# A change to a kernel

A Trainium2 kernel in raw Bass. Each change is traced through the code before it is run; then its result is given, and at the end why.

## The inputs

From the reference program:

~~~python
D_MODEL = 1024
BATCH = 1
SEQ = 256
DEPTH = 1
HEAD_DIM = 64
ATTN_HEADS = 8
ATTN_WIDTH = ATTN_HEADS * HEAD_DIM
ROPE_DIM = HEAD_DIM // 4
ROPE_THETA = 500000.0
DILATED_PATTERNS = ((128, 1), (512, 4), (2048, 16))
HG_HEADS = 4
HG_EXPAND = 128
HG_VDIM = 128
HG_KDIM = HG_HEADS * HG_EXPAND
HG_WIDTH = HG_HEADS * HG_VDIM
HG_CHUNK = 64
MIX_WIDTH = ATTN_WIDTH + HG_WIDTH
IN_SIZES = (ATTN_WIDTH, ATTN_WIDTH, ATTN_WIDTH, HG_KDIM, HG_KDIM, HG_WIDTH, HG_WIDTH)
IN_COLS = sum(IN_SIZES)
D_FF = 2816
EPS = 1e-6
NEG_INF = -1e30
DEPTH_2 = 2
CHUNK = 64
D_A = D_MODEL // 2
S5_H = 16
S5_G = D_A // S5_H
S5_P = 64
DT_MIN = 1e-3
DT_MAX = 1e-1
D_B = D_MODEL - D_A
POOL_WINDOWS = (2, 4, 8, 16)
POOL_GROUPS = len(POOL_WINDOWS)
POOL_C = D_B // POOL_GROUPS
SB_HEADS = 16
SB_HEAD_DIM = D_MODEL // SB_HEADS
SB_BLOCK = 128
N_EXPERTS = 16
N_EXPERT_GROUPS = 4
EXPERTS_PER_GROUP = N_EXPERTS // N_EXPERT_GROUPS
TOP_K = 2
D_EXPERT = 512
PLE_DIM = 256
LN_EPS = 1e-5
F32 = jnp.float32
def setup_inputs(seed=0):
    out = dict(first_inputs(seed))
    for name, value in second_inputs(seed + 1).items():
        if name != "x":
            out[name + "_2"] = value
    return out
def setup_inputs(seed=0):
    import zlib
    import numpy as np
    out = dict(_drawn_inputs(seed))
    spreads = {}
    factors = {'q_norm': 3.985,
     'k_norm': 4.227,
     's5_lambda_re_2': 64.0,
     's5_b_re_2': 3.438,
     'ffn2_norm': 3.438,
     's5_b_im_2': 6.584,
     's5_c_re_2': 2.778,
     's5_c_im_2': 3.234,
     'ln_ffn_g_2': 2.814,
     'ln_ffn_b_2': 2.954}
    for name, (base, spread) in spreads.items():
        noise = np.random.default_rng([zlib.crc32(name.encode()), seed]).standard_normal(out[name].shape)
        drawn = base * np.exp(spread * noise) if base else spread * noise
        out[name] = jnp.asarray(drawn.astype(out[name].dtype))
    for name, factor in factors.items():
        out[name] = (out[name] * factor).astype(out[name].dtype)
    return out
~~~

## The kernel

This version passes the check below. Parts that the changes do not touch are left out, as marked.

~~~python
from contextlib import ExitStack, nullcontext
import math
import numpy as np
import concourse.bass as bass
from concourse import mybir
from concourse.alu_op_type import AluOpType as ALU
F32 = mybir.dt.float32
I32 = mybir.dt.int32
F32R = mybir.dt.float32r
ACT = mybir.ActivationFunctionType
AX = mybir.AxisListType.X
T = 256
# ... lines 13 to 16 left out
SPLIT = 4
# ... lines 18 to 27 left out
    at, out = 0, {}
# ... lines 29 to 44 left out
    def mark(self, *key, by=1):
        self.line.n += by
        self.value[key] = self.line.n
        return self.line.sem, by
    def at(self, *key):
        return self.line.sem, self.value.get(key, 1)
# ... lines 51 to 63 left out
def build(nc, a):
    ctx = ExitStack()
    with ctx:
        base = -(-nc.sbuf_base // 512) * 512
        mem = [0]
        def place(name, at, cols, dt=F32):
# ... lines 70 to 108 left out
        banks = [ctx.enter_context(nc.psum_tensor(f"pb{i}", [128, 512], F32)) for i in range(8)]
# ... lines 110 to 115 left out
        def signal(name, on=None):
            return Signal(on or line(name))
# ... lines 118 to 123 left out
        ident = con("ident")
# ... lines 125 to 133 left out
        def mm(e, out, l, r, start, stop, **kw):
            return e.matmul(out, l, r, start=start, stop=stop, **kw)
# ... lines 136 to 141 left out
        plan, index, whole = [], {}, set()
# ... lines 143 to 226 left out
        def act_split(e, c, upto):
            for n in range(c.split, min(upto + 1, len(plan))):
                if n not in whole:
                    e.wait_ge(land[home[n]], landed[n])
                    if high_gone[n] >= 0:
                        e.wait_ge(*used.at(high_gone[n]))
                    e.copy(split_of(n)[0], raw_of(n)).then_inc(*high.mark(n))
                c.split = n + 1
        def dve_split(e, c, upto):
            for n in range(c.split, min(upto + 1, len(plan))):
                if n not in whole:
                    h, l = split_of(n)
                    e.wait_ge(*high.at(n))
                    e.tensor_tensor(l, raw_of(n), h.bitcast(F32), ALU.subtract).then_inc(*low.mark(n))
                c.split = n + 1
# ... lines 242 to 268 left out
        def dve_rms(e, c, key, add):
            for t in range(2):
                r = rs[:, t:t + 1]
                for h in range(2):
                    f = slice(h * 512, h * 512 + 512)
# ... lines 274 to 283 left out
                for h in range(2):
                    f = slice(h * 512, h * 512 + 512)
# ... lines 286 to 293 left out
        def pe_turn(e, key, src3, ready, between=None, into=(4, 5, 6, 7)):
            for t in range(2):
                if t and between:
                    between()
                for kp in range(4):
                    if kp % 2 == 0:
                        e.wait_ge(*ready(t, kp // 2))
                    for k in range(2):
                        i = e.transpose(banks[into[kp]][:, k * 256 + t * 128:k * 256 + t * 128 + 128],
                                        src3[:, t, (2 * kp + k) * 128:(2 * kp + k + 1) * 128], ident)
                    if t:
                        i.then_inc(*turned.mark(key, kp))
        def act_xt(e, key, weight, into=(4, 5, 6, 7)):
            for kp in range(4):
# ... lines 308 to 311 left out
                else:
                    for k in range(2):
                        i = 2 * kp + k
                        e.activation(XT3[0][:, i, :], P[:, k * 256:k * 256 + 256], ACT.Copy,
                                     scale=weight[:, i:i + 1]).then_inc(*xt_high.mark(key, kp, k))
        def dve_xt(e, key, weight, into=(4, 5, 6, 7)):
            for kp in range(4):
                P = banks[into[kp]]
                if weight is None:
                    k = slice(2 * kp, 2 * kp + 2)
# ... lines 322 to 343 left out
        def pe_finish(e, name, keys, lhs, n, ready=None, first=0):
# ... lines 345 to 348 left out
            for t, h, j in steps:
# ... lines 350 to 359 left out
                elif j == last:
                    i.then_inc(*acc_part.mark(name, t, h))
        class FFN:
            def __init__(self, key, tag, groups, lag, HT):
# ... lines 364 to 368 left out
                self.gated, self.low_part, self.summed = signal(tag + "gated"), signal(tag + "low_part", act), signal(tag + "summed", dve)
# ... lines 370 to 376 left out
        def pe_ffn(e, f):
            def up(n):
                blk, W = weights(e, (f.key, "w13", n), k=8)
                W = both(W, lambda x: x.rearrange("p k (c f) -> p k c f", c=2))
                for half in range(2):
# ... lines 382 to 390 left out
                    i.then_inc(*(used.mark(blk) if half else f.gated.mark(f.key, n)))
# ... lines 392 to 409 left out
        def act_ffn(e, c, f, aside):
            for g in range(f.groups):
                if g in aside:
                    aside[g]()
                for n in (2 * g, 2 * g + 1):
                    blk, s = index[f.key, "w13", n], n % 4 * 256
                    for half, dst in ((0, HS), (1, HF)):
                        e.wait_ge(*(used.at(blk) if half else f.gated.at(f.key, n)))
# ... lines 418 to 422 left out
                    e.activation(HS[:, s:s + 256], HS[:, s:s + 256], ACT.Silu).then_inc(*f.silu.mark(f.key, n))
# ... lines 424 to 427 left out
                    act_split(e, c, blk + SPLIT)
                if f.lag <= g < f.groups - 1:
                    act_split(e, c, index[f.key, "w2", g - f.lag] + SPLIT)
        def dve_ffn(e, c, f, aside):
            for g in range(f.groups):
                if g in aside:
                    aside[g]()
                for n in (2 * g, 2 * g + 1):
# ... lines 436 to 446 left out
                    dve_split(e, c, blk + SPLIT)
                if f.lag <= g < f.groups - 1:
                    dve_split(e, c, index[f.key, "w2", g - f.lag] + SPLIT)
# ... lines 450 to 466 left out
        def pe_proj(e, key, rhs3, P, fresh=None):
# ... lines 468 to 500 left out
        def act_constants(e):
            e.wait_ge(l_par, 16)
            e.copy(rwh[:, 0:128], par("rw"))
            e.activation(rwh[:, 128:240], par("rw", 0, 112), ACT.Copy, scale=0.0).then_inc(*rw_high.mark())
            e.wait_ge(l_con, 16)
            e.copy(identr, ident).then_inc(*ident_done.mark())
# ... lines 507 to 524 left out
            e.tensor_scalar(lb1, lbs, -1.0, 1.0, ALU.mult, ALU.add).then_inc(*lb_done.mark())
        carve = phase()
        F, Gt, G, E1, E2 = (carve(1024) for _ in range(5))
        qk = [carve(1024), carve(1024)]
        V, HI, SHG = carve(1024), carve(1024), carve(1024)
# ... lines 530 to 536 stand in the diff
        G16 = G.rearrange("p (c t) -> p c t", t=64)
        Gt16 = Gt.rearrange("p (c t) -> p c t", t=64)
        gl = G16[:, :, 63:64]
        dec = small(16)
        hss = [small(16), small(16)]
# ... lines 542 to 549 left out
        SHG3 = SHG.rearrange("p (t d) -> p t d", t=2)
        V3 = V.rearrange("p (t d) -> p t d", t=2)
# ... lines 552 to 556 left out
        prv = prev.rearrange("p (c h v) -> p c h v", c=3, h=4)
        hgm = con("hgm").bitcast(I32)
        qT = [x.rearrange("p (g t) -> p g t", g=4) for x in qkT]
        nbias = con("nbias")
        mix_act, mix_dve, mix_pool, mix_pe = line("mix_act"), line("mix_dve"), line("mix_pool"), line("mix_pe")
# ... lines 562 to 568 stand in the diff
        att_max, att_p, mix_low = signal("att_max", mix_dve), signal("att_p", mix_dve), signal("mix_low", mix_dve)
        zeroed, roped = signal("zeroed", mix_pool), signal("roped", mix_pool)
        rec_att, rec_state, rec_out, rec_turned = signal("rec_att", mix_pe), signal("rec_state", mix_pe), signal("rec_out", mix_pe), signal("rec_turned", mix_pe)
        qk_turned, att_z, p_turned, att_v = signal("qk_turned", mix_pe), signal("att_z", mix_pe), signal("p_turned", mix_pe), signal("att_v", mix_pe)
        last_tok = index[("w_tok", 4), 1]
        def pe_rec_head(e, h):
# ... lines 575 to 577 left out
            else:
                e.wait_ge(*tok_kept.at(3, h))
                e.wait_ge(*q_dec.at(1))
                e.wait_ge(*k_dec.at("state"))
            for t in range(2):
                s = slice(t * 128, t * 128 + 128)
                mm(e, P[:, s], E2h[:, h, s], E1h[:, h, s], True, True)
            for t in range(2):
                i = e.transpose(P[:, 256 + t * 128:384 + t * 128], Kst[:, h, t * 128:t * 128 + 128], ident)
            i.then_inc(*rec_att.mark(h))
        def pe_rec_state(e, c):
            P = banks[c % 2]
            e.wait_ge(*ks_kept.at(3))
            e.wait_ge(*tok_kept.at(3, 1))
            if c == 2:
                e.wait_ge(*state_0.at())
            r = slice((c % 2) * 64, (c % 2) * 64 + 64)
            for h in range(4):
                i = mm(e, P[:, h * 128:h * 128 + 128], ks8[r, 2 * h + c // 2, :],
                       HI3[r, c // 2, h * 128:h * 128 + 128], True, True)
            i.then_inc(*rec_state.mark(c))
        def pe_rec_out(e):
            for tt in range(2):
                P = banks[1 - tt]
                e.wait_ge(*state_n.at(2 if tt else 1))
                for h in range(4):
                    hv = slice(h * 128, h * 128 + 128)
                    mm(e, P[:, hv], att8[:, 2 * h + tt, :], HI3[:, tt, hv], h == 0, False, skip_group_check=True)
                for h in range(4):
                    hv = slice(h * 128, h * 128 + 128)
                    for c in (2 * tt, 2 * tt + 1):
                        if c:
                            i = mm(e, P[(c % 2) * 64:(c % 2) * 64 + 64, hv], E1h[:, h, c * 64:c * 64 + 64],
                                   prv[:, c - 1, h, :], False, c % 2 == 1, skip_group_check=True)
                i.then_inc(*rec_out.mark(tt))
        def pe_rec_turn(e):
            e.wait_ge(*rec_gated.at(1))
            for hp in range(2):
                P = banks[1 - hp]
                for k in range(2):
                    for t in range(2):
                        h = 2 * hp + k
                        i = e.transpose(P[:, k * 256 + t * 128:k * 256 + t * 128 + 128],
                                        XN3[:, t, h * 128:h * 128 + 128], ident)
# ... lines 622 to 624 left out
        def pe_qk_turn(e, i):
            q3 = qk[i].rearrange("p (t d) -> p t d", t=2)
            e.wait_ge(*roped.at(i, 1))
            for gp in range(2):
                e.wait_ge(*(qkt_kept.at(0, gp) if i else q_dec.at(1)))
                for k in range(2):
                    for t in range(2):
                        g = 2 * gp + k
# ... lines 633 to 665 stand in the diff
                blk, W = index[("w_tok", 4), half], both(split_of(index[("w_tok", 4), half]), lambda x: x.rearrange("p (k n) -> p k n", k=4))
                if n % 24 == 0:
                    e.wait_ge(*low.at(blk))
                if half == 0 and k == 0 and part == 0:
                    e.wait_ge(*qk_norm.at(1, t))
                i = mm(e, banks[6 + t][:, :], XT3[part == 2][:, 4 * half + k, t * 128:t * 128 + 128], W[part == 1][:, k, :],
                       half == 0 and k == 0 and part == 0, half == 1 and k == 3 and part == 2)
                if n % 24 == 23:
                    i.then_inc(*used.mark(blk))
                elif n == 35:
                    i.then_inc(*half_done.mark(("w_tok", 4)))
        def pe_mix(e):
# ... lines 678 to 681 left out
            pe_tok(e, ("w_tok", 0), 4, 5)
            pe_tok(e, ("w_tok", 1), 6, 7)
            e.wait_ge(*forget.at(1))
            pe_tok(e, ("w_tok", 3), 0, 1)
            e.wait_ge(*qk_norm.at(0, 1))
            pe_tok(e, ("w_tok", 2), 4, 5, between=lambda: (pe_rec_head(e, 0), pe_rec_head(e, 1), pe_qk_turn(e, 0)))
            pe_rec_head(e, 2)
            pe_rec_head(e, 3)
# ... lines 690 to 712 stand in the diff
            e.wait_ge(*mix_low.at("rec", 1))
            pe_finish(e, "w_out", [("w_out", 2), ("w_out", 3)], lambda k: both(XT3, lambda x: x[:, k, :]), 8, first=2)
        def act_mix(e, c):
            act_split(e, c, index["w_hf", 0] + SPLIT - 1)
            for g in range(2):
                e.wait_ge(*used.at(index["w_hf", g]))
                e.activation(F[:, g * 512:g * 512 + 512], banks[g][:, :], ACT.Sigmoid).then_inc(*forget.mark(g))
                act_split(e, c, index["w_hf", g] + SPLIT)
# ... lines 721 to 728 left out
            for g in range(2):
                act_split(e, c, index["w_hq", g] + SPLIT)
            for i in range(2):
                for half in range(2):
                    act_split(e, c, index[("w_tok", i), half] + SPLIT - 1 + (half == 0))
                for t in range(2):
                    tok_done(e, ("w_tok", i), t)
# ... lines 736 to 739 left out
            def kept(i, b, buf, func):
                for t in range(2):
                    tok_done(e, ("w_tok", i), t)
                    e.activation(buf[:, t * 512:t * 512 + 512], banks[b + t][:, :], func).then_inc(*tok_kept.mark(i, t))
            def turned_qk(i, scale):
                for gp in range(2):
                    e.wait_ge(*qk_turned.at(i, gp))
                    e.activation(qkT[i][:, gp * 512:gp * 512 + 512], turned_bank(i, gp)[:, :], ACT.Copy,
                                 scale=scale).then_inc(*qkt_kept.mark(i, gp))
            def exps(h):
                p = PB[h % NP]
                e.wait_ge(*att_max.at(h))
                e.activation(p[:, 0:128], p[:, 0:128], ACT.Exp, scale=-1.0, bias=nmax[:, 2 * h:2 * h + 1],
                             accum_out=aden[:, 2 * h:2 * h + 1])
                e.activation(p[:, 128:384], p[:, 128:384], ACT.Exp, scale=-1.0, bias=nmax[:, 2 * h + 1:2 * h + 2],
                             accum_out=aden[:, 2 * h + 1:2 * h + 2]).then_inc(*att_exp.mark(h))
            def turned_p(h):
                e.wait_ge(*p_turned.at(h))
                if h >= NP:
                    e.wait_ge(*att_v.at(h - NP))
                e.copy(PT[h % NP], banks[4 + h % 2][:, 0:384]).then_inc(*pt_kept.mark(h))
            def values(hp):
                e.wait_ge(*att_v.at(2 * hp + 1))
                e.copy(XT3[0][:, hp, :], banks[6 + hp % 2][:, 0:256]).then_inc(*mix_high.mark("pv", hp))
# ... lines 764 to 766 left out
            def squares(tt):
                e.wait_ge(*rec_out.at(tt))
                for h in range(4):
                    hv = slice(h * 128, h * 128 + 128)
                    i = e.activation(XN3[:, tt, hv], banks[1 - tt][:, hv], ACT.Square,
                                     accum_out=rss[:, 4 * tt + h:4 * tt + h + 1])
                i.then_inc(*rec_sq.mark(tt))
            def roots():
                e.wait_ge(*rec_mean.at())
                e.activation(rss, rss, ACT.Sqrt).then_inc(*rec_root.mark())
            def rec_xt():
                for hp in range(2):
                    e.wait_ge(*rec_turned.at(hp))
                    e.activation(XT3[0][:, 4 + 2 * hp:6 + 2 * hp, :], banks[1 - hp][:, :].rearrange("p (k t) -> p k t", k=2), ACT.Copy,
                                 scale=par("hgn")).then_inc(*mix_high.mark("rec", hp))
            act_split(e, c, index[("w_tok", 3), 0] + SPLIT)
            kept(3, 0, HI, ACT.Copy)
            act_split(e, c, index[("w_tok", 2), 0] + SPLIT)
            kept_head(0)
            kept_head(1)
            turned_qk(0, -0.125)
            kept(2, 4, V, ACT.Copy)
            kept_head(2)
            kept_head(3)
            turned_qk(1, 1.0)
# ... lines 792 to 814 stand in the diff
        def dve_mix(e, c):
            for g in range(2):
                dve_split(e, c, index["w_hf", g] + SPLIT)
            e.wait_ge(*lb_done.now())
            for h in range(4):
# ... lines 820 to 825 left out
            for h in range(4):
                sl = slice(h * 256, h * 256 + 256)
# ... lines 828 to 835 left out
            for g in range(2):
# ... lines 837 to 839 left out
                dve_split(e, c, index["w_hq", g] + SPLIT)
            for i in range(2):
                for half in range(2):
                    dve_split(e, c, index[("w_tok", i), half] + SPLIT - 1 + (half == 0))
# ... lines 844 to 855 left out
            def biased(h):
                p, P = PB[h % NP], banks[2 + h % 2]
                e.wait_ge(*att_z.at(h))
                if h >= NP:
                    e.wait_ge(*p_turned.at(h - NP))
                e.tensor_tensor_reduce(p[:, 0:128], nbias[:, 0:128], P[:, 0:128], 1.0, 1e38, ALU.add, ALU.min,
                                       nmax[:, 2 * h:2 * h + 1])
                e.tensor_tensor_reduce(p[:, 128:384], nbias[:, 128:384], P[:, 128:384], 1.0, 1e38, ALU.add, ALU.min,
                                       nmax[:, 2 * h + 1:2 * h + 2]).then_inc(*att_max.mark(h))
            def scaled(h):
                p = PB[h % NP]
                e.wait_ge(*att_exp.at(h))
                e.reciprocal(aden[:, 2 * h:2 * h + 2], aden[:, 2 * h:2 * h + 2]).then_inc(*c.chain.mark())
                e.wait_ge(*c.chain.now())
                e.tensor_scalar(p[:, 0:128], p[:, 0:128], aden[:, 2 * h:2 * h + 1], None, ALU.mult)
                e.tensor_scalar(p[:, 128:384], p[:, 128:384], aden[:, 2 * h + 1:2 * h + 2], None,
                                ALU.mult).then_inc(*att_p.mark(h))
            def values(hp):
                e.wait_ge(*mix_high.at("pv", hp))
                e.tensor_tensor(XT3[1][:, hp, :], banks[6 + hp % 2][:, 0:256], XT3[0][:, hp, :].bitcast(F32),
                                ALU.subtract).then_inc(*mix_low.mark("pv", hp))
# ... lines 877 to 882 left out
            def states(n):
                e.wait_ge(*rec_state.at(n))
                if n == 1:
                    e.wait_ge(*state_0.at())
                    e.wait_ge(*g_exp.at("dec"))
                else:
                    e.wait_ge(*state_n.now())
                for h in range(4):
                    i = e.scalar_tensor_tensor(prv[:, n, h, :], prv[:, n - 1, h, :], dec[:, 4 * h + n:4 * h + n + 1],
                                               banks[n % 2][:, h * 128:h * 128 + 128], ALU.mult, ALU.add)
                i.then_inc(*state_n.mark(n))
            def means():
# ... lines 895 to 900 stand in the diff
                for tt in range(2):
                    for h in range(4):
                        hv = slice(h * 128, h * 128 + 128)
                        i = e.scalar_tensor_tensor(XN3[:, tt, hv], banks[1 - tt][:, hv], rss[:, 4 * tt + h:4 * tt + h + 1],
                                                   SHG3[:, tt, hv], ALU.mult, ALU.mult)
                    i.then_inc(*rec_gated.mark(tt))
            def rec_xt():
                for hp in range(2):
                    f = slice((4 + 2 * hp) * 256, (6 + 2 * hp) * 256)
                    e.wait_ge(*mix_high.at("rec", hp))
                    k = slice(4 + 2 * hp, 6 + 2 * hp)
                    e.scalar_tensor_tensor(XT3[1][:, k, :], banks[1 - hp][:, :].rearrange("p (k t) -> p k t", k=2), par("hgn"),
                                           XT3[0][:, k, :].bitcast(F32), ALU.mult,
                                           ALU.subtract).then_inc(*mix_low.mark("rec", hp))
            dve_split(e, c, index[("w_tok", 3), 0] + SPLIT)
            masked(0)
            masked(1)
# ... lines 918 to 943 stand in the diff
        def pool_mix(e, c):
            e.wait_ge(*g_exp.at("dec"))
            e.wait_ge(*g_left.at())
            e.memset(attS, 0.0).then_inc(*zeroed.mark())
            for i in range(2):
# ... lines 949 to 1124 left out
        ST = place("states", rest + 6144, 2048).rearrange("p (a c q m) -> p a c q m", a=4, c=2, q=4)
# ... lines 1126 to 1140 left out
        def pe_recent(e):
            e.wait_ge(l_sb, 16)
            e.wait_ge(*tables_done.at())
            for q in range(4):
                for x in range(2):
                    for a_ in range(4):
                        r, j = slice(32 * a_, 32 * a_ + 32), 4 * q + a_
                        i = mm(e, banks[2][r, q * 128:q * 128 + 128], b_lanes[:, x, j, :], CW[:, :, x, j, :], x == 0, x == 1,
                               skip_group_check=True)
            i.then_inc(*recent_done.mark())
        def pe_inputs(e):
            e.wait_ge(*in_kept.at(1))
            for q in range(4):
                for x in range(2):
                    for n in range(4):
                        for a_ in range(4):
                            r, o_ = slice(32 * a_, 32 * a_ + 32), x * 256 + q * 64
                            i = mm(e, banks[4 + a_][:, o_:o_ + 64], BK[3 - n][x][r, q, :], u4[r, q, :, n], n == 0, n == 3)
# ... lines 1159 to 1163 left out
        def pe_direct(e, q):
# ... lines 1165 to 1168 left out
            for l in range(4):
                mm(e, y4[:, :, l:4], KL[:, l, q, :], u4[:, q, :, 0:4 - l], l == 0, False, skip_group_check=True)
        def pe_outputs(e, pair, groups=range(4)):
            for a_ in pair:
                e.wait_ge(*state_re.at(a_))
                e.wait_ge(*state_im.at(a_))
            for q in groups:
                y4 = y_bank(q).rearrange("p (m i) -> p m i", i=4)
                for n in range(4):
                    for x in range(2):
                        for a_ in pair:
                            r, j = slice(32 * a_, 32 * a_ + 32), 4 * q + a_
                            i = mm(e, y4[r, 1:64, n], CW[:, n, x, j, :], ST[:, a_, x, q, 0:63], False, n == 3 and x == 1,
                                   skip_group_check=True)
                if pair[1] == 3:
                    i.then_inc(*y_done.mark(q))
        def pe_windows(e):
# ... lines 1186 to 1189 left out
            for g in range(4):
                P, o_, d = banks[2 + g // 2], g % 2 * 256, slice(g * 128, g * 128 + 128)
                mm(e, P[:, o_:o_ + 128], VT3[:, 0, d], PM[:, g, 0, :], True, True)
                mm(e, P[:, o_ + 128:o_ + 256], VT3[:, 1, d], PM[:, g, 1, :], True, False, skip_group_check=True)
                i = mm(e, P[:, o_ + 128:o_ + 144], VT3[:, 0, d], con("pcross", 16 * g, 16), False, True, skip_group_check=True)
# ... lines 1195 to 1236 left out
        def act_ssm(e, c):
# ... lines 1238 to 1255 left out
            for g in range(4):
                if g % 2 == 0:
                    e.wait_ge(*(used.at(index["pool_w"]) if g else pool_mixed.at()))
                e.activation(XT3[0][:, 4 + g, :], banks[g // 2][:, g % 2 * 256:g % 2 * 256 + 256], ACT.Copy,
# ... lines 1260 to 1267 left out
            for n in [index["pool_w"]] + [index["ab_out", g] for g in range(2)]:
                act_split(e, c, n + SPLIT)
# ... lines 1270 to 1275 left out
            act_split(e, c, index["w_glu"] + SPLIT)
        def dve_ssm(e, c):
# ... lines 1278 to 1300 left out
            dve_split(e, c, index["ab_u", 1] + 2)
# ... lines 1302 to 1304 left out
            for a_ in (2, 3):
                r = slice(32 * a_, 32 * a_ + 32)
# ... lines 1307 to 1310 left out
            for q in range(4):
                i = e.scalar_tensor_tensor(KL[:, 0, q, :], ident, par("sd", q, 1), KL[:, 0, q, :], ALU.mult, ALU.add)
            i.then_inc(*recent_dve.mark("skip"))
            unit(1)
            dve_split(e, c, index["pool_w"])
            unit(2)
            for gp in range(2):
                f = slice(gp * 512, gp * 512 + 512)
# ... lines 1319 to 1329 left out
            dve_split(e, c, index["w_glu"])
# ... lines 1331 to 1333 left out
            dve_split(e, c, index["w_glu"] + 3)
            for mp in range(2):
                f = slice(mp * 512, mp * 512 + 512)
# ... lines 1337 to 1341 left out
            dve_split(e, c, index["w_glu"] + SPLIT)
# ... lines 1343 to 1370 left out
        def dve_norm(e, c, i, add):
# ... lines 1372 to 1374 left out
            for t in range(2):
# ... lines 1376 to 1396 left out
                else:
                    for h in range(2):
                        f = slice(h * 512, h * 512 + 512)
# ... lines 1400 to 1404 left out
                for h in range(2):
                    f = slice(h * 512, h * 512 + 512)
# ... lines 1407 to 1463 left out
        def act_xt_affine(e, c):
            for i in range(8):
                if i == 4:
                    act_split(e, c, index[("sb_v", 0), 1])
# ... lines 1468 to 1475 left out
        def dve_xt_affine(e, c):
# ... lines 1477 to 1480 left out
            for i in range(8):
                if i % 2 == 0:
                    n = index[("sb_v", 0), i // 4]
                    wh, wl = split_of(n)
                    f = slice(512 * (i % 4), 512 * (i % 4) + 1024)
# ... lines 1486 to 1505 left out
        def pe_carry(e, h):
            for t in range(2):
                mm(e, banks[2 * t + h][:, :], ident, X3[:, t, h * 512:h * 512 + 512], True, False)
# ... lines 1509 to 1512 left out
        ZS = [carve(384) for _ in range(12)]
# ... lines 1514 to 1518 left out
        sb_z, sb_kept, sb_exp, sb_log = signal("sb_z", stick_pe), signal("sb_kept", stick_dve), signal("sb_exp", stick_act), signal("sb_log", stick_act)
# ... lines 1520 to 1526 left out
        def pe_values(e, g):
            for hp in (2 * g, 2 * g + 1):
                P = values_bank(hp)
                e.wait_ge(*sb_w.at(2 * hp + 1))
                if hp < 2:
                    e.wait_ge(*sb_kept.at(hp + 6))
                elif hp < 4:
                    e.wait_ge(*sb_kept.at(hp + 8))
                else:
                    e.wait_ge(*sb_after.at(8 + hp))
# ... lines 1537 to 1542 stand in the diff
            tri, ones = con("tri"), con("ones")
            for h in range(4 * g, 4 * g + 4):
                P, ll = banks[4 + h % 4], LL[h % 8]
                e.wait_ge(*sb_strict.at(h))
                if g:
                    e.wait_ge(*sb_after.at(h - 4))
                mm(e, P[:, 256:384], tri, ll[:, 256:384], True, True)
                mm(e, P[:, 0:256], tri, ll[:, 0:256], True, False, skip_group_check=True)
                mm(e, P[:, 128:256], ones, ll[:, 256:384], False, True, skip_group_check=True).then_inc(*sb_sum.mark(h))
        def pe_first_values(e):
            for half in range(2):
                blk = index[("sb_v", 0), half]
                W = both(split_of(blk), lambda x: x.rearrange("p (k n) -> p k n", k=4))
                for t in range(2):
                    for k in range(4):
                        if t == 0:
                            if k == 0:
                                e.wait_ge(*first_half.at(blk))
                            elif k == 2:
# ... lines 1562 to 1568 left out
        def pe_stick(e):
            pe_first_values(e)
            pe_tok(e, ("sb_v", 1), 6, 7)
            for g in range(4):
                if g:
                    e.wait_ge(*sb_kept.at(4 * g - 4))
# ... lines 1575 to 1577 left out
                if g:
                    e.wait_ge(*sb_kept.at(4 * g - 3))
# ... lines 1580 to 1583 left out
                    e.wait_ge(*sv_kept.at(1, 1))
                if g >= 1:
                    pe_sums(e, g - 1)
                q3, k3 = (x[g % 2].rearrange("p (k t) -> p k t", k=2) for x in (sqT, skT))
                e.wait_ge(*sq_kept.at(g))
# ... lines 1589 to 1600 stand in the diff
            pe_finish(e, "sb_out", [("sb_out", 2), ("sb_out", 3)], lambda k: both(OT3, lambda x: x[:, k, :]), 8,
                      lambda j: o_low.at(5 + 2 * j))
        def act_stick(e, c):
            def weigh(g):
                for h in range(4 * g, 4 * g + 4):
                    e.wait_ge(*sb_masked.at(h))
                    e.activation(ZS[h % 12], ZS[h % 12], ACT.Exp).then_inc(*sb_w.mark(h))
            def values(g):
                for hp in (2 * g, 2 * g + 1):
                    e.wait_ge(*sb_o.at(hp))
                    e.copy(OT3[0][:, hp, :], values_bank(hp)[:, 0:256]).then_inc(*o_high.mark(hp))
            for v in range(2):
                for half in range(2):
                    act_split(e, c, index[("sb_v", v), half] + SPLIT - 1 + (half == 0))
# ... lines 1615 to 1617 left out
            act_split(e, c, index[("sb_v", 1), 1] + SPLIT)
            for g in range(4):
                e.wait_ge(*used.at(index["sb_q", g]))
                e.activation(sqT[g % 2], banks[0][:, :], ACT.Copy, scale=0.125).then_inc(*sq_kept.mark(g))
                act_split(e, c, index["sb_k", g] + SPLIT)
# ... lines 1623 to 1625 left out
                if g >= 2:
                    values(g - 2)
                for h in range(4 * g, 4 * g + 4):
                    e.wait_ge(*sb_kept.at(h))
                    if h >= 8:
                        e.wait_ge(*sb_sum.at(h - 8))
                    e.activation(LL[h % 8], ZS[h % 12], ACT.Abs).then_inc(*c.chain.mark("abs", h))
# ... lines 1633 to 1641 left out
            act_split(e, c, index["sb_out", 0] + SPLIT)
            weigh(3)
            values(2)
            values(3)
            act_split(e, c, index["sb_out", 1] + SPLIT)
        def dve_stick(e, c):
            def values(g):
                for hp in (2 * g, 2 * g + 1):
                    e.wait_ge(*o_high.at(hp))
                    e.tensor_tensor(OT3[1][:, hp, :], values_bank(hp)[:, 0:256], OT3[0][:, hp, :].bitcast(F32),
                                    ALU.subtract).then_inc(*o_low.mark(hp))
            def after(g):
                for h in range(4 * g, 4 * g + 4):
                    z = ZS[h % 12]
                    e.wait_ge(*sb_sum.at(h))
                    e.tensor_tensor(z, z, banks[4 + h % 4][:, 0:384], ALU.subtract).then_inc(*sb_after.mark(h))
            dve_split(e, c, index[("sb_v", 1), 1] + SPLIT)
            dve_affine(e, c)
            for g in range(4):
                e.wait_ge(*used.at(index["sb_k", g]))
                e.tensor_copy(skT[g % 2], banks[1][:, :]).then_inc(*sk_kept.mark(g))
                if g >= 2:
                    values(g - 2)
                if g >= 1:
                    after(g - 1)
                for h in range(4 * g, 4 * g + 4):
                    e.wait_ge(*sb_z.at(h))
                    if h >= 12:
                        e.wait_ge(*sb_o.at((h - 12) // 2))
                    e.tensor_copy(ZS[h % 12], banks[h % 4][:, 0:384]).then_inc(*sb_kept.mark(h))
                dve_split(e, c, index["sb_k", g] + SPLIT)
                for h in range(4 * g, 4 * g + 4):
                    e.wait_ge(*sb_log.at(h))
                    e.scalar_tensor_tensor(LL[h % 8], ZS[h % 12], 0.0, LL[h % 8], ALU.max,
                                           ALU.add).then_inc(*sb_keep.mark(h))
            after(3)
            dve_split(e, c, index["sb_out", 0] + SPLIT)
            values(2)
            values(3)
            dve_split(e, c, index["sb_out", 1] + SPLIT)
        def pool_stick(e, c):
            strict2 = con("strict").unsqueeze(1).to_broadcast([128, 2, 128])
            neg2 = con("neg").unsqueeze(1).to_broadcast([128, 2, 128])
            for g in range(5):
                if g >= 1:
                    for h in range(4 * g - 4, 4 * g):
                        z = ZS[h % 12]
# ... lines 1689 to 1710 left out
        scores, gated, ple_kept = signal("scores"), signal("gated"), signal("ple_kept")
# ... lines 1712 to 1749 left out
        def pe_logits(e, i):
            e.wait_ge(*logits_kept.at(i))
            for t in range(2):
                j = e.transpose(banks[1][:, t * 16:t * 16 + 16], LGT[0:16, t * 128:t * 128 + 128], ident[0:16, 0:16])
# ... lines 1754 to 1760 left out
        def dve_router(e, c, i):
# ... lines 1762 to 1793 left out
            e.tensor_tensor(g3, g3, wsum.unsqueeze(2).to_broadcast([128, 2, 16]), ALU.mult).then_inc(*gated.mark(i))
        def pe_places(e, i):
            P = banks[0]
            mask2 = mask.rearrange("p (t e) -> p t e", t=2)
            e.wait_ge(*gated.at(i))
# ... lines 1799 to 1818 left out
        def pe_gather(e, P, dp, q):
            for k in range(2):
                d = slice((2 * q + k) * 128, (2 * q + k) * 128 + 128)
# ... lines 1822 to 1847 left out
        def act_before_moe(e, c, i):
            act_logits(e, i)
            act_split(e, c, index[("ple_gate", i), 2])
            act_scores(e, i)
            act_split(e, c, index[("ple_gate", i), 3])
            e.copy(XNr, Xs).then_inc(*x_copied.mark(i))
            for b in (0, 1, 3, 2):
                if b == 0:
                    e.wait_ge(*acc_half.at(("ple_gate", i)))
                elif b == 3:
# ... lines 1858 to 1862 left out
        def dve_before_moe(e, c, i):
            dve_split(e, c, index[("ple_gate", i), 2])
            dve_router(e, c, i)
            dve_split(e, c, index[("ple_gate", i), 3])
            g3 = gat.rearrange("p (t e) -> p t e", t=2)
            e.wait_ge(*gated.at(i))
# ... lines 1869 to 1918 left out
        def pe_slots(e, s):
# ... lines 1920 to 1985 left out
            def turn_places():
                e.wait_ge(*ident_done.at())
                e.wait_ge(*ple_added.at(i, 2))
                for q in range(4):
                    if q == 1:
                        e.wait_ge(*gate_kept.at(i))
                    for k in range(2):
                        for t in range(2):
                            j = mm(e, banks[q][:, k * 256 + t * 128:k * 256 + t * 128 + 128],
                                   Pm3[:, t, (2 * q + k) * 128:(2 * q + k) * 128 + 128], identr, k == 0 and t == 0, True,
                                   skip_group_check=True)
# ... lines 1997 to 2028 left out
        def act_slots(e, c, s):
            i = s.i
            def silu(p, n):
# ... lines 2032 to 2034 left out
                e.activation(SL[n], banks[5 + n][:, 0:256], ACT.Silu).then_inc(*s.silu.mark(p, n))
            def kept(p, n):
                e.wait_ge(*s.turned.at(p, n))
                e.copy(HT4[p % 2][:, 2 * n:2 * n + 2, :], banks[7][:, 0:256]).then_inc(*s.h_kept.mark(p, n))
            def high(p, h):
# ... lines 2040 to 2044 left out
                e.activation(Y[h][0], down_bank(p, h)[:, :], ACT.Copy, scale=slot_gate[:, p:p + 1]).then_inc(*s.y_high.mark(p, h))
# ... lines 2046 to 2063 left out
        def dve_slots(e, c, s):
# ... lines 2065 to 2070 left out
            def kept(dp, q):
                e.wait_ge(*s.gathered.at(dp, q))
                e.tensor_copy(XG[dp % 2][:, q * 512:q * 512 + 512], banks[7][:, :]).then_inc(*s.x_kept.mark(dp, q))
# ... lines 2074 to 2104 left out
        def pe_dense(e, f):
# ... lines 2106 to 2144 left out
            e.wait_ge(*f.kept.at())
# ... lines 2146 to 2183 left out
        def dve_dense(e, c, f):
            e.wait_ge(*f.turned.at())
            e.tensor_copy(gT[0:16, :], banks[4][0:16, 0:256]).then_inc(*f.kept.mark())
# ... lines 2187 to 2493 left out
~~~

## The check

Each version is built for the chip and then run in the instruction-level simulator with its race detector on. The run must end, and the outputs must be finite and agree with the reference within bounds. A version can fail by a data race, a semaphore race, a deadlock, NaN or inf, wrong values, a read of memory that it has not written, or a refusal by the build. The simulator fills memory that was never written with NaN and refuses most reads of bytes that still belong to an earlier tile.

## Change 1, to the kernel above

~~~diff
--- before.py
+++ after.py
@@ -530,7 +530,7 @@
         qkT = [carve(1024), carve(1024)]
         attS, ksT = G, F
         prev = carve(1536)
-        NP = 3
+        NP = 4
         PB = [carve(384) for _ in range(NP)]
         PT = [carve(384) for _ in range(NP)]
         rope_t = PT[NP - 1]
@@ -562,7 +562,7 @@
         forget, log_f, g_exp, qk_sq = signal("forget", mix_act), signal("log_f", mix_act), signal("g_exp", mix_act), signal("qk_sq", mix_act)
         qk_root, tok_kept, state_0, qkt_kept = signal("qk_root", mix_act), signal("tok_kept", mix_act), signal("state_0", mix_act), signal("qkt_kept", mix_act)
         att_exp, pt_kept, ks_kept, rec_sq = signal("att_exp", mix_act), signal("pt_kept", mix_act), signal("ks_kept", mix_act), signal("rec_sq", mix_act)
-        rec_root, mix_high = signal("rec_root", mix_act), signal("mix_high", mix_act)
+        rec_root, mix_high, gate_silu = signal("rec_root", mix_act), signal("mix_high", mix_act), signal("gate_silu", mix_act)
         forget_mix, scan_done, g_left, k_dec = signal("forget_mix", mix_dve), signal("scan_done", mix_dve), signal("g_left", mix_dve), signal("k_dec", mix_dve)
         q_dec, qk_mean, qk_norm, att_masked = signal("q_dec", mix_dve), signal("qk_mean", mix_dve), signal("qk_norm", mix_dve), signal("att_masked", mix_dve)
         state_n, rec_mean, rec_gated = signal("state_n", mix_dve), signal("rec_mean", mix_dve), signal("rec_gated", mix_dve)
@@ -633,33 +633,36 @@
                         j = e.transpose(turned_bank(i, gp)[:, k * 256 + t * 128:k * 256 + t * 128 + 128],
                                         q3[:, t, g * 128:g * 128 + 128], ident)
                 j.then_inc(*qk_turned.mark(i, gp))
-        def pe_scores(e, h):
-            r, hp, P = slice((h % 2) * 64, (h % 2) * 64 + 64), h // 2, banks[2 + h % 2]
-            if h < 2:
-                e.wait_ge(*qkt_kept.at(1, 1))
-            else:
-                e.wait_ge(*att_max.at(h - 2))
-            mm(e, P[:, 0:128], qT[0][r, hp, 0:128], qT[1][r, hp, 0:128], True, True)
-            mm(e, P[:, 128:384], qT[0][r, hp, 128:256], qT[1][r, hp, :], True, True).then_inc(*att_z.mark(h))
-        def pe_turn_p(e, h):
-            P, p = banks[4 + h % 2], PB[h % NP]
-            e.wait_ge(*att_p.at(h))
-            if h < 2:
-                e.wait_ge(*tok_kept.at(2, h))
-            else:
-                e.wait_ge(*pt_kept.at(h - 2))
-            for j in range(3):
-                i = e.transpose(P[:, j * 128:j * 128 + 128], p[:, j * 128:j * 128 + 128], ident)
-            i.then_inc(*p_turned.mark(h))
-        def pe_pv(e, h):
-            P, p = banks[6 + h // 2 % 2], PT[h % NP]
-            o_, hv = slice((h % 2) * 64, (h % 2) * 64 + 64), slice(h * 64, h * 64 + 64)
-            e.wait_ge(*pt_kept.at(h))
-            if h % 2 == 0:
-                e.wait_ge(*(tok_kept.at(4, h // 2) if h < 4 else mix_low.at("pv", h // 2 - 2)))
-            mm(e, P[o_, 0:128], V3[:, 0, hv], p[:, 0:128], True, True)
-            mm(e, P[o_, 128:256], V3[:, 0, hv], p[:, 128:256], True, False)
-            mm(e, P[o_, 128:256], V3[:, 1, hv], p[:, 256:384], False, True).then_inc(*att_v.mark(h))
+        def pe_scores(e, hp):
+            e.wait_ge(*(att_max.at(2 * hp - 1) if hp else qkt_kept.at(1, 1)))
+            for x in range(2):
+                r = slice(x * 64, x * 64 + 64)
+                mm(e, banks[2 + x][:, 0:128], qT[0][r, hp, 0:128], qT[1][r, hp, 0:128], True, True)
+            for x in range(2):
+                r = slice(x * 64, x * 64 + 64)
+                mm(e, banks[2 + x][:, 128:384], qT[0][r, hp, 128:256], qT[1][r, hp, :], True, True).then_inc(*att_z.mark(2 * hp + x))
+        def pe_turn_p(e, hp):
+            for h in (2 * hp, 2 * hp + 1):
+                P, p = banks[4 + h % 2], PB[h % NP]
+                e.wait_ge(*att_p.at(h))
+                if h < 2:
+                    e.wait_ge(*tok_kept.at(2, h))
+                else:
+                    e.wait_ge(*pt_kept.at(h - 2))
+                for j in range(3):
+                    i = e.transpose(P[:, j * 128:j * 128 + 128], p[:, j * 128:j * 128 + 128], ident)
+                i.then_inc(*p_turned.mark(h))
+        def pe_pv(e, hp):
+            P, pair = banks[6 + hp % 2], [(x, 2 * hp + x, slice(x * 64, x * 64 + 64), slice((2 * hp + x) * 64, (2 * hp + x) * 64 + 64))
+                                          for x in range(2)]
+            e.wait_ge(*pt_kept.at(2 * hp + 1))
+            e.wait_ge(*(tok_kept.at(4, hp) if hp < 2 else mix_low.at("pv", hp - 2)))
+            for x, h, o_, hv in pair:
+                mm(e, P[o_, 0:128], V3[:, 0, hv], PT[h % NP][:, 0:128], True, True)
+            for x, h, o_, hv in pair:
+                mm(e, P[o_, 128:256], V3[:, 0, hv], PT[h % NP][:, 128:256], True, False, skip_group_check=True)
+            for x, h, o_, hv in pair:
+                mm(e, P[o_, 128:256], V3[:, 1, hv], PT[h % NP][:, 256:384], False, True, skip_group_check=True).then_inc(*att_v.mark(h))
         def pe_gate(e, first, stop):
             for n in range(first, stop):
                 half, t, k, part = n // 24, n // 12 % 2, n // 3 % 4, n % 3
@@ -690,23 +693,26 @@
             pe_qk_turn(e, 1)
             pe_gate(e, 0, 8)
             pe_rec_state(e, 0)
-            for i in range(10):
-                if i < 8:
-                    pe_scores(e, i)
-                if i in (1, 2):
-                    pe_rec_state(e, i)
-                elif i == 3:
-                    pe_rec_out(e)
-                if i < 3:
-                    pe_gate(e, 8 + 13 * i, 21 + 13 * i if i < 2 else 48)
-                if 2 <= i <= 9:
-                    pe_turn_p(e, i - 2)
-                if 3 <= i < 9:
-                    pe_pv(e, i - 3)
+            pe_scores(e, 0)
+            pe_gate(e, 8, 24)
+            pe_rec_state(e, 1)
+            pe_gate(e, 24, 32)
+            pe_scores(e, 1)
+            pe_rec_state(e, 2)
+            pe_turn_p(e, 0)
+            pe_gate(e, 32, 48)
+            pe_scores(e, 2)
+            pe_turn_p(e, 1)
+            pe_rec_out(e)
+            pe_pv(e, 0)
+            pe_scores(e, 3)
+            pe_pv(e, 1)
+            pe_turn_p(e, 2)
+            pe_pv(e, 2)
+            pe_turn_p(e, 3)
             e.wait_ge(*mix_low.at("pv", 1))
             pe_down(e, "w_out", XT3, range(1), 2, free=lambda b: att_max.at(6 + b) if b < 2 else pt_kept.at(4 + b))
-            pe_pv(e, 6)
-            pe_pv(e, 7)
+            pe_pv(e, 3)
             pe_rec_turn(e)
             e.wait_ge(*mix_low.at("pv", 3))
             pe_down(e, "w_out", XT3, range(1, 2), 2)
@@ -792,23 +798,34 @@
             e.wait_ge(*rec_state.at(0))
             e.copy(prev[:, 0:512], banks[0][:, :]).then_inc(*state_0.mark())
             act_split(e, c, index[("w_tok", 2), 1] + SPLIT)
-            for i in range(12):
-                if i < 8:
-                    exps(i)
-                if i == 1:
-                    act_split(e, c, index[("w_tok", 4), 0] + SPLIT)
-                elif i == 3:
-                    kept(4, 6, SHG, ACT.Silu)
-                    act_split(e, c, index[("w_tok", 4), 1] + SPLIT)
-                    squares(0)
-                if 2 <= i <= 9:
-                    turned_p(i - 2)
-                if i >= 5 and i % 2:
-                    values((i - 5) // 2)
-                if i == 8:
-                    squares(1)
-                elif i == 10:
-                    roots()
+            exps(0)
+            exps(1)
+            act_split(e, c, index[("w_tok", 4), 0] + SPLIT)
+            exps(2)
+            exps(3)
+            turned_p(0)
+            turned_p(1)
+            kept(4, 6, SHG, ACT.Copy)
+            exps(4)
+            turned_p(2)
+            turned_p(3)
+            exps(5)
+            squares(0)
+            exps(6)
+            values(0)
+            exps(7)
+            turned_p(4)
+            turned_p(5)
+            values(1)
+            act_split(e, c, index[("w_tok", 4), 1] + SPLIT)
+            squares(1)
+            turned_p(6)
+            turned_p(7)
+            values(2)
+            e.wait_ge(*tok_kept.at(4, 1))
+            e.activation(SHG, SHG, ACT.Silu).then_inc(*gate_silu.mark())
+            roots()
+            values(3)
             rec_xt()
             for g in range(2):
                 act_split(e, c, index["w_out", g] + SPLIT)
@@ -895,6 +912,7 @@
                 e.wait_ge(*rec_sq.at(1))
                 e.tensor_scalar(rss, rss, 1.0 / 128, 1e-6, ALU.mult, ALU.add).then_inc(*rec_mean.mark())
             def gated():
+                e.wait_ge(*gate_silu.at())
                 e.wait_ge(*rec_root.at())
                 e.reciprocal(rss, rss).then_inc(*c.chain.mark())
                 e.wait_ge(*c.chain.now())
@@ -918,26 +936,33 @@
             dve_split(e, c, index[("w_tok", 2), 0] + SPLIT)
             masked(2)
             masked(3)
-            for i in range(12):
-                if i < 8:
-                    biased(i)
-                if 1 <= i <= 8:
-                    scaled(i - 1)
-                if i >= 5 and i % 2:
-                    values((i - 5) // 2)
-                if i == 0:
-                    dve_split(e, c, index[("w_tok", 2), 1] + SPLIT)
-                elif i == 1:
-                    states(1)
-                    dve_split(e, c, index[("w_tok", 4), 0] + SPLIT)
-                elif i == 2:
-                    states(2)
-                elif i == 3:
-                    dve_split(e, c, index[("w_tok", 4), 1] + SPLIT)
-                elif i == 9:
-                    means()
-                elif i == 10:
-                    gated()
+            biased(0)
+            biased(1)
+            scaled(0)
+            scaled(1)
+            dve_split(e, c, index[("w_tok", 2), 1] + SPLIT)
+            states(1)
+            biased(2)
+            biased(3)
+            dve_split(e, c, index[("w_tok", 4), 0] + SPLIT)
+            scaled(2)
+            scaled(3)
+            states(2)
+            biased(4)
+            biased(5)
+            scaled(4)
+            scaled(5)
+            values(0)
+            biased(6)
+            biased(7)
+            scaled(6)
+            scaled(7)
+            values(1)
+            dve_split(e, c, index[("w_tok", 4), 1] + SPLIT)
+            means()
+            values(2)
+            gated()
+            values(3)
             rec_xt()
             for g in range(2):
                 dve_split(e, c, index["w_out", g] + SPLIT)
@@ -1537,6 +1562,8 @@
                 for h in (2 * hp, 2 * hp + 1):
                     o_, hv, ww = slice((h % 2) * 64, (h % 2) * 64 + 64), slice(h * 64, h * 64 + 64), ZS[h % 12]
                     mm(e, P[o_, 0:256], SV3[:, 0, hv], ww[:, 0:256], True, False, skip_group_check=True)
+                for h in (2 * hp, 2 * hp + 1):
+                    o_, hv, ww = slice((h % 2) * 64, (h % 2) * 64 + 64), slice(h * 64, h * 64 + 64), ZS[h % 12]
                     i = mm(e, P[o_, 128:256], SV3[:, 1, hv], ww[:, 256:384], False, True, skip_group_check=True)
                 i.then_inc(*sb_o.mark(hp))
         def pe_sums(e, g):
@@ -1589,12 +1616,16 @@
                 e.wait_ge(*sk_kept.at(g))
                 if g >= 2:
                     e.wait_ge(*o_low.at(2 * g - 3))
-                for h in range(4 * g, 4 * g + 4):
-                    r, hp, P = slice((h % 2) * 64, (h % 2) * 64 + 64), h % 4 // 2, banks[h % 4]
-                    if g and h % 4 >= 2:
-                        e.wait_ge(*sb_kept.at(h - 4))
-                    mm(e, P[:, 0:256], k3[r, hp, 0:128], q3[r, hp, :], True, True)
-                    mm(e, P[:, 256:384], k3[r, hp, 128:256], q3[r, hp, 128:256], True, True).then_inc(*sb_z.mark(h))
+                for hp in range(2):
+                    if g and hp:
+                        e.wait_ge(*sb_kept.at(4 * g - 1))
+                    for x in range(2):
+                        r = slice(x * 64, x * 64 + 64)
+                        mm(e, banks[2 * hp + x][:, 0:256], k3[r, hp, 0:128], q3[r, hp, :], True, True)
+                    for x in range(2):
+                        r, h = slice(x * 64, x * 64 + 64), 4 * g + 2 * hp + x
+                        mm(e, banks[2 * hp + x][:, 256:384], k3[r, hp, 128:256], q3[r, hp, 128:256], True,
+                           True).then_inc(*sb_z.mark(h))
             pe_down(e, "sb_out", OT3, range(1), free=lambda b: sb_kept.at(12 + b))
             pe_down(e, "sb_out", OT3, range(1, 2), between=lambda: (pe_sums(e, 3), pe_values(e, 2)))
             pe_values(e, 3)
~~~

### Trace

1. Hunks in order.
 - `NP = 4`: one more 384-column buffer each in `PB` and `PT`, 3072 bytes per partition; `rope_t` becomes `PT[3]`.
 - A new signal `gate_silu` on the line `mix_act`.
 - `pe_scores`, `pe_turn_p`, `pe_pv` take a head pair `hp`; banks 2/3, 4/5, 6/7; semaphores `att_z`, `p_turned`, `att_v`.
 - `pe_mix`: the ten-trip loop becomes a straight list.
 - `act_mix`: the twelve-trip loop becomes a list; `SHG` is copied first and put through Silu later.
 - `gated()` gains a wait on `gate_silu`.
 - `dve_mix`: the loop becomes a list.
 - `pe_values`: the two heads' start matmuls come before both accumulating ones.
 - `pe_stick`: scores paired over banks `2*hp+x`.

2. `NP`. The growth is 3072 bytes; the limit of `carve` is left out, so the total cannot be checked against it. `PB[h % 4]`: `biased(h)` for h >= 4 waits `p_turned.at(h - NP)`, so head 4 waits for head 0's transposes to finish reading `PB[0]`. `PT[h % 4]`: `turned_p(h)` waits `att_v.at(h - NP)`. `rope_t` on `PT[3]`: the first attention write there is `turned_p(3)`, which depends through `p_turned`, `att_z` and `qkt_kept(1, 1)` on `pe_qk_turn(1)`, which waits `roped.at(1, 1)`. That closes the alias as far as the printed lines show.

3. `pe_scores`. Pair hp writes banks 2 and 3. For hp = 1 the wait is `att_max.at(1)`. `biased(0)` and `biased(1)` mark `mix_dve` in that order, so both readers are done. The two row tiles (partitions 0-63 and 64-127) write different banks, so the Trainium skill's warning in "PSUM — Partial Sum Buffer" on different row tiles in one bank is not met. The second matmul's start in a bank clears only bits, leaving columns 0:128 intact.

4. `pe_pv`. Heads 2hp and 2hp+1 write partitions 0:64 and 64:128 of one bank. Does the start of x = 1 destroy the open group of x = 0? The same skill page limits the clear to the bank times the quadrants written; quadrants 0-1 and 2-3 are disjoint, so both sums survive. The waits are `pt_kept.at(2 * hp + 1)`, which covers the even head because `turned_p` goes in order, and `tok_kept.at(4, hp)` or `mix_low.at("pv", hp - 2)` for the bank. `pe_values` has the same disjoint quadrants, and both start matmuls precede their accumulating ones. It closes likewise.

5. Gate and `SHG`. The gate slices are 0-8, 8-24, 24-32, 32-48: all 48 once. n = 23 marks `used` for half 0 before `scores(1)`; n = 35 and n = 47 fall in the last slice. ACT's `act_split(e, c, index[("w_tok", 4), 0] + SPLIT)` after `exps(1)` depends on the PE only up to work that follows `scores(0)` without any need of `exps(2)`. `kept(4, 6, SHG, ACT.Copy)` fills both halves, the in-place Silu waits `tok_kept.at(4, 1)`, and `gated()` waits `gate_silu.at()`. No reader of `SHG3` precedes the Silu.

6. The three queues are run together by hand, each stopping at its own waits.
 - PE `scores(0)` gives `att_z` 0 and 1; DVE `biased(0)`, `biased(1)`; ACT `exps(0)`, `exps(1)`; DVE `scaled(0)`, `scaled(1)`.
 - PE gate to 24, `rec_state(1)`, gate to 32, `scores(1)` after `att_max(1)`, `rec_state(2)` (`state_0` is marked by ACT before `exps(0)`), `turn_p(0)`.
 - DVE `states(1)`, `biased(2)`, `biased(3)`, split, then `scaled(2)`, `scaled(3)` after ACT's `exps(2)`, `exps(3)`; `states(2)`.
 - PE gate to 48, `scores(2)` after `att_max(3)`, `turn_p(1)` after ACT's `turned_p(0)`, `turned_p(1)`. `rec_out` follows: tt = 0 rewrites bank 1 after `states(1)` read it, tt = 1 rewrites bank 0 after `states(2)`.
 - ACT `kept(4)`, then `exps(4)`, which needs DVE `biased(4)`; that waits `p_turned(0)`, done. PE `pv(0)`, `scores(3)` after `att_max(5)`, `pv(1)` after `pt_kept(3)`.
 - ACT `turned_p(2)`, `turned_p(3)`, `exps(5)`; DVE `scaled(4)`, `scaled(5)`; PE `turn_p(2)`. All of this proceeds.

7. The next trip. After `exps(5)` and `squares(0)` ACT has, in order, `exps(6)`, `values(0)`, `exps(7)`. `exps(6)` begins with `e.wait_ge(*att_max.at(h))` for h = 6. The only mark is in `biased(6)` on DVE.
 DVE after `scaled(5)` has, in order, `values(0)`, `biased(6)`, `biased(7)`. Its `values(0)` begins with `e.wait_ge(*mix_high.at("pv", hp))` for hp = 0. The only mark is in ACT's `values(0)`, `e.copy(XT3[0][:, hp, :], ...)`, which stands behind `exps(6)`.
 So ACT waits for DVE's `biased(6)`; DVE cannot reach it before ACT's `values(0)`; ACT cannot reach that before `exps(6)` passes.

8. Can either wait be met by another increment? `att_max` lies on `mix_dve` and `mix_high` on `mix_act`; `mark` stores the running count `self.line.n`, so the value of `att_max(6)` exceeds every count reached by DVE instructions before `biased(6)`, and likewise `mix_high("pv", 0)` exceeds the count after `att_exp(6)`. Each line is marked by one engine, in order. Neither wait can pass early. The Trainium skill's page "PSUM — Partial Sum Buffer" states that the ScalarE and VectorE queues are strict FIFO, so no later instruction overtakes the wait.
 The removed loops had the order that avoids this: at i = 5 DVE issued `biased(5)`, `scaled(4)`, `values(0)` against ACT's `exps(5)`, `turned_p(3)`, `values(0)`, and `biased(6)` with `exps(6)` only came at i = 6, after `values(0)` on both sides.

9. PE meanwhile stops in `pe_pv(e, 2)`, at `pt_kept.at(5)`, which ACT's `turned_p(5)` behind `exps(7)` would mark. It supplies nothing to the cycle.

10. `pe_stick`. For g >= 1 and hp = 1 the wait `sb_kept.at(4 * g - 1)` covers DVE's copies of the previous scores from banks 2 and 3, since DVE copies heads in order; for g >= 2 `pe_values(e, g - 2)` writes these banks again, and the wait `o_low.at(2 * g - 3)` covers the reads of those values. The hp = 0 banks rest on the `sb_kept` waits for 4g-4 and 4g-3 earlier in the loop, and on the waits for `sq_kept` and `sk_kept` before the scores. Row tiles again go to separate banks. It closes, though the run does not get there.

11. Weighing. No unordered access was found in the parts that run before the stop. The cycle of step 7 is independent of timing: ACT at `exps(6)`, DVE at `values(0)`. The one earlier possibility is a build refusal over the 3072 bytes, for which no printed line speaks. The forecast is a hang in the mixer at head 6.

Verdict before the run: it deadlocks (chance of passing: 2 in 100).

### Result

The version deadlocked.

~~~text
DeadlockException: Deadlock detected!
simulate(): machine quiescent with 27 timeline(s) still parked — deadlock:
  core 0 I-10815: parked on SemWait { wait: SyncWait { sync_type: semaphore, id: 154, ant_name: Some("mix_dve"), wait_mode: sem_ge_imm, wait_value: Some(35), wait_reg: None }, receive_overhead_ns: 8 }
  core 0 I-12693: parked on SemWait { wait: SyncWait { sync_type: semaphore, id: 153, ant_name: Some("mix_act"), wait_mode: sem_ge_imm, wait_value: Some(42), wait_reg: None }, receive_overhead_ns: 7 }
  core 0 I-14278: parked on SemWait { wait: SyncWait { sync_type: semaphore, id: 129, ant_name: Some("l_cm"), wait_mode: sem_ge_imm, wait_value: Some(16), wait_reg: None }, receive_overhead_ns: 35 }
[cut]
~~~

## Trying a fix

Step 7's cycle: of the three entries shown before the cut, `mix_dve` 35 fits `att_max(6)` in ACT's `exps(6)`, and `mix_act` 42 fits `mix_high("pv", 0)` in DVE's `values(0)`. ACT's `values(0)` must precede `exps(6)`, as the old loops had it; DVE stays untouched.

~~~diff
--- before.py
+++ after.py
@@ -812,6 +812,6 @@
             exps(5)
             squares(0)
+            values(0)
             exps(6)
-            values(0)
             exps(7)
             turned_p(4)
~~~

ACT's `values(0)` needs only `att_v(1)`, which `pe_pv(e, 0)` gives before `scores(3)`. It frees DVE's `values(0)`, `biased(6)` and `biased(7)`, then `exps(6)` and `exps(7)`. The later pairs agree: `values(1)` follows `exps(7)`, `means()` precedes `roots()`, and `gated()` precedes `values(3)`. The write to `XT3` still follows the last gate matmul. The remaining risk is a hidden fault in `pe_down`, the left-out splits or the stick scores, none of which ran, so a pass is likely. Chance of passing: 88 in 100.

The patched version passed the check.

The run confirms that the patch cures the cycle and that the paired matmuls pass with it, though no hunk was tested alone; the patched version was not run on a chip. It gives up only `exps(6)` ahead of `values(0)`. With DVE's list left as it is, ACT's `values(0)` has to come before `exps(6)`; moving DVE's `biased(6)` before its `values(0)` would also open the cycle. "none of which ran" is false: `act_split` for `("w_tok", 4), 0` ran after `exps(1)`.

## Why change 1 failed

The deciding rule comes from the code: each engine's list runs in order, and each of the two waits can be met only by a count that one engine reaches in its own order. A chip would hang too, since neither wait can ever be met there; it was not run on one.

The trace in hindsight. The forecast was right. Step 7 decided it, and step 8 rightly placed `values(0)` at i = 5 on both engines of the old loops. Step 2 left the space total open because the limit of `carve` is left out; the run reached simulation, so the build did not refuse the 3072 bytes. Step 5's claim about `act_split` rested partly on left-out planning lines; the stop at the later pair fits it. The first result does not test the `pe_stick` pairing of step 10, but the patched version keeps it and passes.

To carry over. When unrolled loops on two engines are reordered by hand, list for each engine the waits in issue order and check that no wait's only marker stands behind a wait on the other engine that in turn needs something later in the first, directly or through a third engine.
